# A change to a kernel

A Trainium2 kernel in Tile. Each change is traced through the code before it is run; then its result is given, and at the end why.

## The inputs

From the reference program:

~~~python
D_MODEL = 1024
BATCH = 1
SEQ = 512
DEPTH = 1
RET_HEADS = 8
RET_DK = 64
RET_DV = 128
DN_HEADS = 8
DN_DK = 128
DN_DV = 128
CHUNK = 128
SHORT_CONV = 4
FFN_CONV = 3
D_FF = 2816
ROPE_BASE = 10000.0
EPS = 1e-6
GN_EPS = 1e-5
RET_QK = RET_HEADS * RET_DK
RET_V = RET_HEADS * RET_DV
DN_QK = DN_HEADS * DN_DK
DN_V = DN_HEADS * DN_DV
SPLITS = (RET_QK, RET_QK, RET_V, RET_V, DN_QK, DN_QK, DN_V, DN_V, DN_HEADS, DN_HEADS, D_MODEL, D_MODEL)
D_IN = sum(SPLITS)
DN_CONV_CH = 2 * DN_QK + DN_V
kernel_name = "retention_gated_deltanet_convffn_hybrid"
_drawn_inputs = setup_inputs
def setup_inputs(seed: int = 0) -> dict:
    key = jax.random.key(seed)
    ks = jax.random.split(key, 20)
    f32 = jnp.float32
    nrm = lambda k, shape, s: jax.random.normal(k, shape, f32) * s
    dt = jnp.exp(jax.random.uniform(ks[6], (DEPTH, DN_HEADS), f32, np.log(1e-3), np.log(1e-1)))
    return {
        "x": jax.random.normal(ks[0], (BATCH, SEQ, D_MODEL), f32),
        "g_mix": 1.0 + nrm(ks[1], (DEPTH, D_MODEL), 0.05),
        "w_in": nrm(ks[2], (DEPTH, D_MODEL, D_IN), D_MODEL ** -0.5),
        "ret_norm_g": 1.0 + nrm(ks[3], (DEPTH, RET_V), 0.05),
        "dn_conv_w": nrm(ks[4], (DEPTH, SHORT_CONV, DN_CONV_CH), SHORT_CONV ** -0.5),
        "dn_a_log": jnp.log(jax.random.uniform(ks[5], (DEPTH, DN_HEADS), f32, 1.0, 16.0)),
        "dn_dt_bias": dt + jnp.log(-jnp.expm1(-dt)),
        "dn_norm_g": 1.0 + nrm(ks[7], (DEPTH, DN_DV), 0.05),
        "w_ret_br": nrm(ks[8], (DEPTH, RET_V, D_MODEL), RET_V ** -0.5),
        "w_dn_br": nrm(ks[9], (DEPTH, DN_V, D_MODEL), DN_V ** -0.5),
        "w_o": nrm(ks[10], (DEPTH, D_MODEL, D_MODEL), D_MODEL ** -0.5),
        "g_ffn": 1.0 + nrm(ks[11], (DEPTH, D_MODEL), 0.05),
        "w_up": nrm(ks[12], (DEPTH, D_MODEL, 2 * D_FF), D_MODEL ** -0.5),
        "ffn_conv_w": nrm(ks[13], (DEPTH, FFN_CONV, 2 * D_FF), FFN_CONV ** -0.5),
        "ffn_conv_b": nrm(ks[14], (DEPTH, 2 * D_FF), 0.01),
        "w_down": nrm(ks[15], (DEPTH, D_FF, D_MODEL), D_FF ** -0.5),
        "g_final": 1.0 + nrm(ks[16], (D_MODEL,), 0.05),
    }
def setup_inputs(seed=0):
    import zlib
    import numpy as np
    out = dict(_drawn_inputs(seed))
    spreads = {}
    factors = {'ret_norm_g': 3.634, 'dn_norm_g': 3.374, 'ffn_conv_b': 8.0}
    for name, (base, spread) in spreads.items():
        noise = np.random.default_rng([zlib.crc32(name.encode()), seed]).standard_normal(out[name].shape)
        drawn = base * np.exp(spread * noise) if base else spread * noise
        out[name] = __import__('jax').numpy.asarray(drawn.astype(out[name].dtype))
    for name, factor in factors.items():
        out[name] = (out[name] * factor).astype(out[name].dtype)
    return out
~~~

## The kernel

This version passes the check below.

~~~python
from contextlib import ExitStack
import numpy as np
import concourse.bacc as bacc
import concourse.bass as bass
import concourse.tile as tile
from concourse import bass_utils, mybir
F32 = mybir.dt.float32
F32R = mybir.dt.float32r
AF = mybir.ActivationFunctionType
ALU = mybir.AluOpType
PSUM = bass.MemoryType.PSUM
DRAM = bass.MemoryType.DRAM
P = 128
T = 512
D = 1024
NT = T // P
KT = D // P
H = 8
RDK = 64
DFF = 2816
NF = DFF // P
EPS = 1e-6
GN_EPS = 1e-5
DK_SCALE = 128 ** -0.5
RQ, RK, RV, RG, DQ, DK_, DV_, DZ, DB, GR, GD = (
    0, 512, 1024, 2048, 3072, 4096, 5120, 6144, 7168, 7184, 8208)
P_CW, P_RG, P_DG, P_FW, P_FB, P_BA, P_N = 0, 96, 104, 105, 237, 281, 409
C_ID, C_U, C_QD, C_VD, C_GC, C_RC, C_RS, C_N = 0, 128, 256, 768, 776, 780, 1036, 1292
def weight_blocks():
    b = []
    for h in range(H):
        b += [("c", "w_in", o + h * P) for o in (DK_, DQ, DV_)]
    for o in (RQ, RK, RV, RV + 512):
        b += [("r", "w_in", 2 * i, o) for i in range(4)]
    b += [("c", "w_in", DZ + c * P) for c in range(8)]
    b += [("c", "w_in", RG + c * P) for c in range(8)]
    for c in range(8):
        b += [("c", "w_in", GD + c * P), ("c", "w_in", GR + c * P),
              ("c", "w_dn_br", c * P), ("c", "w_ret_br", c * P)]
    for o in (0, 512):
        b += [("r", "w_o", 2 * i, o) for i in range(4)]
    for j in range(NF):
        b += [("c", "w_up", j * P), ("c", "w_up", DFF + j * P)]
    for o in (0, 512):
        b += [("r", "w_down", 2 * i, o) for i in range(NF // 2)]
    return b
BLOCKS = weight_blocks()
def body(nc, tc, ctx, io):
    vec, act, pe, pool, sp = nc.vector, nc.scalar, nc.tensor, nc.gpsimd, nc.sync
    const = ctx.enter_context(tc.tile_pool(name="const", bufs=1))
    heap = ctx.enter_context(tc.tile_pool(name="heap", bufs=1))
    wp = ctx.enter_context(tc.tile_pool(name="wp", bufs=1))
    mini = ctx.enter_context(tc.tile_pool(name="mini", bufs=1))
    psp = ctx.enter_context(tc.tile_pool(name="psp", bufs=8, space=PSUM))
    dram = ctx.enter_context(tc.tile_pool(name="dram", bufs=1, space=DRAM))
    mix = ExitStack()
    small = mix.enter_context(tc.tile_pool(name="small", bufs=1))
    late = []
    HEAP, HEAP2, RAWB, WB = 56, 20, 3, 4
    def S(name, dt=F32):
        return heap.tile([P, T], dt, name=name, tag="s", bufs=HEAP)
    def S2(name, dt=F32):
        return late[0].tile([P, T], dt, name=name, tag="s2", bufs=HEAP2)
    def s4(name, n=4, bufs=16):
        return mini.tile([P, n], F32, name=name, tag=f"n{n}", bufs=bufs)
    def PS(name):
        return psp.tile([P, T], F32, name=name, tag="ps")
    def v3(ap, n=4):
        return ap.rearrange("p (n f) -> p n f", n=n)
    def bc(ap, f=P):
        return ap.unsqueeze(2).to_broadcast([ap.shape[0], ap.shape[1], f])
    def ck(n, f=P):
        return slice(n * f, (n + 1) * f)
    clock = [0.0]
    tasks = []
    def spawn(gen, after=0.0):
        tasks.append([clock[0] + after, gen])
    def poll():
        for task in list(tasks):
            if task[0] <= clock[0]:
                try:
                    d = next(task[1])
                    task[0] = max(task[0], clock[0] - 1.0) + d
                except StopIteration:
                    tasks.remove(task)
    def passed(us):
        clock[0] += us
    def hold(cond):
        n = 0
        while not cond():
            passed(0.2)
            poll()
            n += 1
            assert n < 100000
    ready = {}
    traced = [0]
    def ensure(upto):
        while traced[0] <= min(upto, len(BLOCKS) - 1):
            i = traced[0]
            traced[0] += 1
            with tc.high_priority():
                raw = wp.tile([P, D], F32, name="wraw", tag="wraw", bufs=RAWB)
                sp.dma_start(raw, io["w"][i])
                hi = wp.tile([P, D], F32R, name="whi", tag="whi", bufs=WB)
                act.copy(hi, raw)
                lo = wp.tile([P, D], F32R, name="wlo", tag="wlo", bufs=WB)
                vec.tensor_tensor(lo, raw, hi.bitcast(F32), ALU.subtract)
            ready[i] = (hi, lo)
    cursor = [0]
    def take(kind):
        i = cursor[0]
        cursor[0] += 1
        assert BLOCKS[i][0] == kind
        ensure(i + WB)
        hi, lo = ready.pop(i)
        n = 8 if kind == "c" else 2
        return v3(hi, n), v3(lo, n)
    def mm3(ps, whi, wlo, xhi, xlo, start, stop):
        pe.matmul(ps, whi, xhi, start=start, stop=False)
        pe.matmul(ps, whi, xlo, start=False, stop=False)
        pe.matmul(ps, wlo, xhi, start=False, stop=stop)
    def dense_c(x, name):
        whi, wlo = take("c")
        ps = PS(name)
        for k in range(KT):
            mm3(ps, whi[:, k], wlo[:, k], x[0][k], x[1][k], k == 0, k == KT - 1)
            passed(0.65)
            poll()
        return ps
    def dense_r(pss, x, k0=0, nb=4, last=KT, done=None):
        for i in range(nb):
            whi, wlo = take("r")
            for t in range(NT):
                for kk in range(2):
                    k = k0 + 2 * i + kk
                    mm3(pss[t], x[0][k][:, ck(t)], x[1][k][:, ck(t)], whi[:, kk], wlo[:, kk],
                        k == 0, k == last - 1)
                    passed(0.65)
                if done and i == nb - 1:
                    spawn(done(t))
                poll()
    cst = const.tile([P, 256], F32, name="cst")
    cst2 = small.tile([P, C_N - 256], F32, name="cst2")
    prm = const.tile([P, P_N], F32, name="prm")
    ident = cst[:, C_ID:C_ID + P]
    umask = cst[:, C_U:C_U + P]
    ones = const.tile([P, P], F32, name="ones")
    vec.memset(ones, 1.0)
    mhalf = const.tile([P, 4], F32, name="mhalf")
    vec.memset(mhalf, -0.5)
    def rsqrt(out, ms):
        pool.tensor_tensor(out, ms, mhalf[:, :out.shape[1]], ALU.pow)
    def load_rows(src, n, S=S):
        g = [S(f"{n}{i}") for i in range(2)]
        for i in range(2):
            sp.dma_start(g[i], src[ck(i, T)].partition_broadcast(P))
        return g
    def row_scale(ssq):
        r = s4("rs", 2)
        vec.scalar_tensor_tensor(r[:, :1], ssq[:, :1], EPS, ssq[:, 1:], ALU.add, ALU.add)
        rsqrt(r[:, 1:], r[:, :1])
        return r[:, 1:]
    def half_ssq(ssq, i, half, junk):
        act.activation(junk, half, AF.Square, scale=1.0 / 32.0, accum_out=ssq[:, i:i + 1])
    def scale_rows(halves, rr, g, xs):
        for i in range(2):
            vec.scalar_tensor_tensor(xs[i], halves[i], rr, g[i], ALU.mult, ALU.mult)
    def split(dst_hi, dst_lo, src):
        act.copy(dst_hi, src)
        vec.tensor_tensor(dst_lo, src, dst_hi.bitcast(F32), ALU.subtract)
    def transpose4(src, name):
        pt = PS(name)
        for n in range(NT):
            pe.transpose(pt[:, ck(n)], src[:, ck(n)], ident)
        passed(0.43)
        return pt
    xv = io["x"].rearrange("(t p) d -> t p d", p=P)
    x_in = [[S(f"x{t}{i}") for i in range(2)] for t in range(NT)]
    for t in range(NT):
        for i in range(2):
            sp.dma_start(x_in[t][i], xv[t, :, ck(i, T)])
        if t == 0:
            gmix = load_rows(io["g_mix"], "gmix")
            sp.dma_start(cst, io["cst"][:, :256])
    sp.dma_start(prm, io["prm"])
    xs_all = []
    for t in range(NT):
        xs = [S(f"xs{t}{i}") for i in range(2)]
        ssq = s4("ssqx", 2)
        for i in range(2):
            half_ssq(ssq, i, x_in[t][i], xs[i])
        scale_rows(x_in[t], row_scale(ssq), gmix, xs)
        xs_all.append(xs)
    ensure(0)
    alog = const.tile([P, H], F32, name="alog")
    sp.dma_start(alog, io["dn_a_log"].partition_broadcast(P))
    dtb = const.tile([P, H], F32, name="dtb")
    sp.dma_start(dtb, io["dn_dt_bias"].partition_broadcast(P))
    ensure(1)
    sp.dma_start(cst2, io["cst"][:, 256:])
    ba_r = v3(prm[:, P_BA:P_BA + P], 8)
    ba_hi = const.tile([P, 8, 16], F32R, name="ba_hi")
    ba_lo = const.tile([P, 8, 16], F32R, name="ba_lo")
    split(ba_hi, ba_lo, ba_r)
    uhi = [S(f"uhi{k}", F32R) for k in range(KT)]
    ulo = [S(f"ulo{k}", F32R) for k in range(KT)]
    u = (uhi, ulo)
    for hf in range(2):
        for k2 in range(KT // 2):
            pt = PS("pt")
            for kk in range(2):
                k = 2 * k2 + kk
                for t in range(2):
                    pe.transpose(pt[:, ck(2 * kk + t)], xs_all[2 * hf + t][k // 4][:, ck(k % 4)], ident)
            for kk in range(2):
                k = 2 * k2 + kk
                split(uhi[k][:, ck(hf, 256)], ulo[k][:, ck(hf, 256)], pt[:, ck(kk, 256)])
    def t48(name):
        return const.tile([P, NT, H], F32, name=name)
    def hn(name):
        return const.tile([P, H, NT], F32, name=name)
    def flat(a):
        return a.rearrange("p h n -> p (h n)")
    beta, G, eG, egl, ekd = hn("beta"), hn("G"), hn("eG"), hn("egl"), hn("ekd")
    g_dram = dram.tile([32, P], F32, name="g_dram")
    e_dram = dram.tile([32, P], F32, name="e_dram")
    have = set()
    def decays(pba):
        ba_c = const.tile([16, T], F32, name="ba_c")
        act.copy(ba_c, pba[:16])
        yield 0.9
        pbt = PS("pbt")
        for t in range(NT):
            pe.transpose(pbt[:, ck(t, 16)], ba_c[:, ck(t)], ident[:16, :16])
        ba = const.tile([P, NT, 16], F32, name="ba")
        e = const.tile([P, NT, 16], F32, name="e")
        ea = const.tile([P, H], F32, name="ea")
        act.activation(ea, alog, AF.Exp)
        vec.tensor_copy(ba, pbt[:, :64].rearrange("p (t c) -> p t c", c=16))
        vec.tensor_tensor(ba[:, :, 8:], ba[:, :, 8:], dtb.unsqueeze(1).to_broadcast([P, NT, H]), ALU.add)
        vec.scalar_tensor_tensor(e, ba, -1.0, ba, ALU.mult, ALU.min)
        act.activation(e, e, AF.Exp)
        z, z2, pl = t48("z"), t48("z2"), t48("pl")
        ec = e[:, :, 8:]
        vec.tensor_scalar(z, ec, 2.0, None, ALU.add)
        vec.reciprocal(z, z)
        vec.tensor_tensor(z, z, ec, ALU.mult)
        vec.tensor_tensor(z2, z, z, ALU.mult)
        vec.tensor_scalar(pl, z2, 2.0 / 17.0, 2.0 / 15.0, ALU.mult, ALU.add)
        for m in (13, 11, 9, 7, 5, 3, 1):
            vec.tensor_tensor(pl, pl, z2, ALU.mult)
            vec.tensor_scalar(pl, pl, 2.0 / m, None, ALU.add)
        vec.tensor_tensor(pl, pl, z, ALU.mult)
        vec.scalar_tensor_tensor(pl, ba[:, :, 8:], 0.0, pl, ALU.max, ALU.add)
        gneg = hn("gneg")
        vec.scalar_tensor_tensor(gneg.rearrange("p h n -> p n h"), pl, -1.0,
                                 ea.unsqueeze(1).to_broadcast([P, NT, H]), ALU.mult, ALU.mult)
        num, den = t48("num"), t48("den")
        vec.scalar_tensor_tensor(num, ba[:, :, :8], 0.0, e[:, :, :8], ALU.is_ge, ALU.max)
        vec.tensor_scalar(den, e[:, :, :8], 1.0, None, ALU.add)
        vec.reciprocal(den, den)
        vec.tensor_tensor(beta.rearrange("p h n -> p n h"), num, den, ALU.mult)
        yield 6.0
        pg = PS("pg")
        pe.matmul(pg[:, :32], umask, flat(gneg), start=True, stop=True)
        pe.matmul(pg[:, 32:64], ones, flat(gneg), start=True, stop=True)
        gl = hn("gl")
        vec.tensor_copy(flat(G), pg[:, :32])
        vec.tensor_copy(flat(gl), pg[:, 32:64])
        vec.tensor_tensor(ekd, gl, G, ALU.subtract)
        act.activation(eG, G, AF.Exp)
        act.activation(egl, gl, AF.Exp)
        act.activation(ekd, ekd, AF.Exp)
        yield 1.5
        pgt = PS("pgt")
        pe.transpose(pgt[:32, :P], flat(G), ident)
        pe.transpose(pgt[:32, P:2 * P], flat(eG), ident)
        gt = const.tile([32, 2 * P], F32, name="gt")
        vec.tensor_copy(gt, pgt[:32, :2 * P])
        sp.dma_start(g_dram, gt[:, :P])
        sp.dma_start(e_dram, gt[:, P:])
        have.add("G")
    em, egb = {}, {}
    def row_of(d, h):
        return d[4 * h:4 * h + 4, :].rearrange("n f -> (n f)").partition_broadcast(P)
    def decay_tiles(hs):
        while "G" not in have:
            yield 0.3
        for h in hs:
            gb = S(f"gb{h}")
            sp.dma_start(gb, row_of(g_dram, h))
            for n in range(NT):
                vec.tensor_scalar(gb[:, ck(n)], gb[:, ck(n)], G[:, h, n:n + 1], None, ALU.subtract)
            vec.scalar_tensor_tensor(gb, gb, -1.0, gb, ALU.mult, ALU.min)
            act.activation(gb, gb, AF.Exp)
            em[h] = gb
            yield 0.0
    def conv_silu(ps, ci, name):
        w = prm[:, P_CW + 4 * ci:P_CW + 4 * ci + 4]
        acc = S(name)
        act.activation(acc, ps, AF.Identity, scale=w[:, 3:4])
        for j in (2, 1, 0):
            s = 3 - j
            vec.scalar_tensor_tensor(acc[:, s:], ps[:, :T - s], w[:, j:j + 1], acc[:, s:], ALU.mult, ALU.add)
        act.activation(acc, acc, AF.Silu)
        return acc
    GH = 4
    NS = GH * NT
    NP = 4 * NS
    tts = [small.tile([P, NT, P], F32, name=f"tt{i}") for i in range(GH)]
    tas = [small.tile([P, NT, 64], F32, name=f"ta{i}") for i in range(GH)]
    for tl in tts + tas:
        pool.memset(tl, 0.0)
    a_dram = [dram.tile([4, GH, NT, 32, 32], F32, name=f"a_dram{g}") for g in range(2)]
    x_dram = [dram.tile([4, GH, NT, 32, 32], F32, name=f"x_dram{g}") for g in range(2)]
    R32 = [ck(b, 32) for b in range(4)]
    heads = [dict(h=h, got=set()) for h in range(H)]
    def k_front(hd, ps):
        h = hd["h"]
        kT = hd["kT"] = conv_silu(ps, 8 + h, f"k{h}")
        yield 5.0
        pkk = PS("pkk")
        for n in range(NT):
            pe.matmul(pkk[:, ck(n)], kT[:, ck(n)], kT[:, ck(n)], start=True, stop=True)
        passed(0.87)
        A = hd["A"] = S(f"A{h}")
        ssk = s4("ssk")
        for n in range(NT):
            vec.scalar_tensor_tensor(A[:, ck(n)], pkk[:, ck(n)], 1.0, ident, ALU.mult, ALU.mult,
                                     accum_out=ssk[:, n:n + 1])
        vec.tensor_scalar(ssk, ssk, EPS, None, ALU.add)
        rk = s4("rk")
        rsqrt(rk, ssk)
        while h not in em:
            yield 0.3
        c1, c2, s = (mini.tile([P, 4], F32, name=n, tag=n, bufs=10) for n in ("c1", "c2", "sr"))
        vec.tensor_tensor(c1, beta[:, h], rk, ALU.mult)
        vec.tensor_tensor(s, c1, rk, ALU.mult)
        vec.scalar_tensor_tensor(c2, s, -1.0, eG[:, h], ALU.mult, ALU.mult)
        for n in range(NT):
            vec.scalar_tensor_tensor(A[:, ck(n)], pkk[:, ck(n)], s[:, n:n + 1], em[h][:, ck(n)], ALU.mult, ALU.mult)
        pool.affine_select(v3(em[h]), v3(em[h]), [[0, NT], [1, P]], ALU.is_ge, 0.0, base=0, channel_multiplier=-1)
        hd["c1"], hd["c2"] = c1, c2
        for b in range(4):
            sp.dma_start(a_dram[h // GH][b, h % GH].rearrange("n i j -> i n j"), v3(A)[R32[b], :, R32[b]])
        hd["got"].add("k")
    def q_front(hd, ps):
        h = hd["h"]
        gb = S(f"egb{h}")
        sp.dma_start(gb, row_of(e_dram, h))
        qT = hd["qT"] = conv_silu(ps, h, f"q{h}")
        yield 5.0
        pqt = transpose4(qT, "pqt")
        ssq = s4("ssqq")
        junk = S("junk")
        for n in range(NT):
            act.activation(junk[:, ck(n)], pqt[:, ck(n)], AF.Square, accum_out=ssq[:, n:n + 1])
        vec.tensor_scalar(ssq, ssq, EPS, None, ALU.add)
        rq = s4("rq")
        rsqrt(rq, ssq)
        rqs = hd["rqs"] = mini.tile([P, 4], F32, name="rqs", tag="rqs", bufs=10)
        vec.tensor_scalar(rqs, rq, DK_SCALE, None, ALU.mult)
        while "k" not in hd["got"]:
            yield 0.3
        pqk = PS("pqk")
        for n in range(NT):
            pe.matmul(pqk[:, ck(n)], hd["kT"][:, ck(n)], qT[:, ck(n)], start=True, stop=True)
        passed(0.87)
        hd["attn"] = em.pop(h)
        vec.tensor_tensor(hd["attn"], pqk, hd["attn"], ALU.mult)
        vec.tensor_tensor(qT, qT, gb, ALU.mult)
        hd["got"].add("q")
    def v_front(hd, ps):
        vT = conv_silu(ps, 16 + hd["h"], f"v{hd['h']}")
        yield 5.0
        while "k" not in hd["got"]:
            yield 0.3
        pvt = transpose4(vT, "pvt")
        hd["vtok"] = S(f"vtok{hd['h']}")
        vec.tensor_tensor(v3(hd["vtok"]), v3(pvt), bc(hd["c1"]), ALU.mult)
        hd["got"].add("v")
    def solve(g):
        group = heads[g * GH:(g + 1) * GH]
        while not all("k" in hd["got"] for hd in group):
            yield 0.3
        while g > 0 and not all("o" in hd["got"] for hd in heads[(g - 1) * GH:g * GH]):
            yield 0.3
        sa = [heap.tile([P, 32, 16], F32, name=f"sa{i}", tag="s", bufs=HEAP) for i in range(2)]
        adv = a_dram[g].rearrange("b h n i j -> (b h n) i j")
        for i in range(2):
            sp.dma_start(sa[i][:NP], adv[:, :, ck(i, 16)])
        xx = small.tile([P, 32, 32], F32, name="xx", tag="xx", bufs=1)
        tmp = small.tile([P, 32, 32], F32, name="xtmp", tag="xtmp", bufs=1)
        pool.memset(xx[:NP], 0.0)
        pool.memset(xx.rearrange("p a b -> p (a b)")[:NP, ::33], 1.0)
        yield 5.0
        for j in range(31):
            shp = [NP, j + 1, 31 - j]
            a = sa[j // 16][:NP, j + 1:, j % 16].unsqueeze(1).to_broadcast(shp)
            tv, xv_ = tmp[:NP, :j + 1, j + 1:], xx[:NP, :j + 1, j + 1:]
            vec.tensor_tensor(tv, a, xx[:NP, :j + 1, j:j + 1].to_broadcast(shp), ALU.mult)
            vec.tensor_tensor(xv_, xv_, tv, ALU.subtract)
            yield 0.6
        sp.dma_start(x_dram[g].rearrange("b h n i j -> (b h n) (i j)"), xx[:NP].rearrange("p a b -> p (a b)"))
        for i, hd in enumerate(group):
            for b in range(4):
                sp.dma_start(tts[i][R32[b], :, R32[b]], x_dram[g][b, i].rearrange("n j i -> j n i"))
        yield 5.5
        for i, hd in enumerate(group):
            spawn(solve_up(hd, i), i * 1.0)
    def solve_up(hd, i):
        tt, ta, A = tts[i], tas[i], v3(hd["A"])
        R = R32
        vec.transpose(ta[R[0], :, :32], tt[R[0], :, R[0]])
        vec.transpose(ta[R[1], :, 32:], tt[R[1], :, R[1]])
        vec.transpose(ta[R[2], :, :32], tt[R[2], :, R[2]])
        pm, pn = PS("pm0"), PS("pn0")
        for n in range(NT):
            c = ck(n, 32)
            pe.matmul(pm[:32, c], A[R[1], n, R[0]], tt[R[1], n, R[1]], start=True, stop=True)
            pe.matmul(pn[:32, c], A[R[3], n, R[2]], tt[R[3], n, R[3]], start=True, stop=True)
        passed(0.5)
        m1 = S("m1")
        vec.tensor_scalar(m1[R[0], :128], pm[:32, :128], -1.0, None, ALU.mult)
        vec.tensor_scalar(m1[R[2], :128], pn[:32, :128], -1.0, None, ALU.mult)
        yield 1.3
        pm, pn = PS("pm1"), PS("pn1")
        for n in range(NT):
            c = ck(n, 32)
            c2_ = slice(256 + n * 32, 288 + n * 32)
            pe.matmul(pm[:32, c], ta[R[0], n, :32], m1[R[0], c], start=True, stop=True)
            pe.matmul(pn[:32, c], ta[R[2], n, :32], m1[R[2], c], start=True, stop=True)
            pe.matmul(pm[:32, c2_], m1[R[0], c], ta[R[0], n, :32], start=True, stop=True)
        passed(0.7)
        act.copy(tt[R[0], :, R[1]], v3(pm[:32, :128]))
        act.copy(tt[R[2], :, R[3]], v3(pn[:32, :128]))
        act.copy(ta[R[1], :, :32], v3(pm[:32, 256:384]))
        yield 1.5
        pm = PS("pm2")
        for n in range(NT):
            pe.matmul(pm[:64, ck(n, 64)], A[64:, n, :64], tt[64:, n, 64:], start=True, stop=True)
        passed(0.45)
        vec.tensor_scalar(m1[:64, 128:384], pm[:64, :256], -1.0, None, ALU.mult)
        pkt = transpose4(hd["kT"], "pkt")
        hd["ktok"] = S(f"ktok{hd['h']}")
        vec.tensor_tensor(v3(hd["ktok"]), v3(pkt), bc(ekd[:, hd["h"]]), ALU.mult)
        yield 0.8
        pm = PS("pm3")
        for n in range(NT):
            pe.matmul(pm[:64, ck(n, 64)], ta[:64, n], m1[:64, 128 + n * 64:192 + n * 64], start=True, stop=True)
        passed(0.45)
        act.copy(tt[:64, :, 64:], v3(pm[:64, :256]))
        while not {"q", "v"} <= hd["got"]:
            yield 0.3
        yield 0.8
        yield from scan(hd, i)
    doT = {}
    def scan(hd, i):
        h = hd["h"]
        o = S(f"o{h}")
        ssqo = s4("ssqo")
        st = None
        for n in range(NT):
            c = ck(n)
            ps = v3(PS("psc"))
            R = hd["vtok"][:, c]
            if n > 0:
                pe.matmul(ps[:, 0], hd["kT"][:, c], st, start=True, stop=True)
                passed(0.22)
                R = small.tile([P, P], F32, name="R", tag="R", bufs=5)
                vec.scalar_tensor_tensor(R, ps[:, 0], hd["c2"][:, n:n + 1], hd["vtok"][:, c], ALU.mult, ALU.add)
                yield 0.6
            pe.matmul(ps[:, 1], tts[i][:, n], R, start=True, stop=True)
            passed(0.22)
            vn = small.tile([P, P], F32, name="vn", tag="vn", bufs=5)
            act.copy(vn, ps[:, 1])
            yield 0.6
            if n < NT - 1:
                pe.matmul(ps[:, 3], hd["ktok"][:, c], vn, start=True, stop=True)
            if n > 0:
                pe.matmul(ps[:, 2], hd["qT"][:, c], st, start=True, stop=False)
            pe.matmul(ps[:, 2], hd["attn"][:, c], vn, start=(n == 0), stop=True)
            passed(0.65)
            if n < NT - 1:
                sn = small.tile([P, P], F32, name="Sn", tag="Sn", bufs=8)
                if n == 0:
                    vec.tensor_copy(sn, ps[:, 3])
                else:
                    vec.scalar_tensor_tensor(sn, st, egl[:, h, n:n + 1], ps[:, 3], ALU.mult, ALU.add)
                st = sn
            act.activation(o[:, c], ps[:, 2], AF.Identity, scale=hd["rqs"][:, n:n + 1])
            junk = small.tile([P, P], F32, name="junk", tag="junk", bufs=2)
            act.activation(junk, o[:, c], AF.Square, accum_out=ssqo[:, n:n + 1])
            yield 0.6
        ms = s4("mso")
        vec.tensor_scalar(ms, ssqo, 1.0 / P, EPS, ALU.mult, ALU.add)
        r = s4("ro")
        rsqrt(r, ms)
        vec.tensor_tensor(v3(o), v3(o), bc(r), ALU.mult)
        hd["got"].add("o")
        yield 2.5
        pt = transpose4(o, "pot")
        d = S(f"doT{h}")
        act.activation(d, pt, AF.Identity, scale=prm[:, P_DG:P_DG + 1])
        doT[h] = d
        for key in ("kT", "qT", "A", "attn", "vtok", "ktok"):
            hd.pop(key)
    rc = cst2[:, C_RC - 256:C_RC].rearrange("p (t c) -> p t c", t=NT)
    rs = cst2[:, C_RS - 256:C_RS].rearrange("p (t c) -> p t c", t=NT)
    qdec = cst2[:, C_QD - 256:C_QD - 256 + T]
    vdec = cst2[:, C_VD - 256:C_VD - 248]
    gch = cst2[:, C_GC - 256:C_GC - 252]
    rqT, rkT, krot = [None] * NT, [None] * NT, [None] * NT
    rv = [[None, None] for _ in range(NT)]
    def rotary(ps, t, name):
        def hv(a):
            return a.rearrange("p (h c) -> p h c", c=64)
        x, y = S(name), S("roty")
        v, yv = hv(ps), hv(y)
        vec.tensor_tensor(hv(x), v, rc[:, t].unsqueeze(1).to_broadcast([P, 8, 64]), ALU.mult)
        vec.tensor_tensor(yv[:, :, :32], v[:, :, 32:], rs[:, t, :32].unsqueeze(1).to_broadcast([P, 8, 32]), ALU.mult)
        vec.tensor_tensor(yv[:, :, 32:], v[:, :, :32], rs[:, t, 32:].unsqueeze(1).to_broadcast([P, 8, 32]), ALU.mult)
        vec.tensor_tensor(x, x, y, ALU.add)
        return x
    def rq_front(pss):
        def done(t):
            x = rotary(pss[t], t, "qrot")
            yield 3.0
            pt = transpose4(x, "prqT")
            q = S(f"rqT{t}")
            vec.tensor_tensor(q, pt, qdec, ALU.mult)
            rqT[t] = v3(q)
        return done
    def rk_front(pss):
        def done(t):
            x = rotary(pss[t], t, f"krot{t}")
            yield 3.0
            pt = transpose4(x, "prkT")
            k = S(f"rkT{t}")
            act.copy(k, pt)
            rkT[t], krot[t] = v3(k), v3(x)
        return done
    def rv_front(c):
        def of(pss):
            def done(t):
                v = S(f"rv{t}{c}")
                vec.tensor_tensor(v3(v), v3(pss[t]), bc(vdec[:, 4 * c:4 * c + 4]), ALU.mult)
                rv[t][c] = v
                yield 0.0
            return done
        return of
    roT = {}
    states = {}
    def ret_scores(h):
        hp, e = divmod(h, 2)
        r = ck(e, 64)
        ps = PS("prs")
        for n in range(NT):
            pe.matmul(ps[:, ck(n)], rkT[n][r, hp], rqT[n][r, hp], start=True, stop=True)
        passed(0.87)
        sT = S("sT")
        vec.tensor_tensor(v3(sT), v3(ps), umask.unsqueeze(1).to_broadcast([P, NT, P]), ALU.mult)
        return sT
    def ret_state(hp):
        sts = states[hp] = [None]
        for n in range(NT - 1):
            vv = rv[n][hp // 2][:, slice((2 * hp % 4) * P, (2 * hp % 4 + 2) * P)]
            pk = PS("pkv")
            pe.matmul(pk[:, :256], krot[n][:, hp], vv, start=True, stop=True)
            passed(0.43)
            st = small.tile([P, P], F32, name="rS", tag="rS", bufs=7)
            for e in range(2):
                r = ck(e, 64)
                if n == 0:
                    vec.tensor_copy(st[r], pk[r, ck(e)])
                else:
                    vec.tensor_tensor(st[r], pk[r, ck(e)], sts[n][r], ALU.add)
            act.activation(st, st, AF.Identity, scale=gch[:, hp:hp + 1])
            sts.append(st)
            yield 0.4
    def ret_out(h, sT):
        hp, e = divmod(h, 2)
        r = ck(e, 64)
        po = PS("pro")
        st6 = small.tile([P, NT, 6], F32, name="st6", tag="st6", bufs=4)
        mv = small.tile([P, NT, 2], F32, name="mv", tag="mv", bufs=4)
        for n in range(NT):
            vv = rv[n][hp // 2][:, ck(h % 4)]
            pe.matmul(po[:, ck(n)], sT[:, ck(n)], vv, start=True, stop=(n == 0))
            if n > 0:
                pe.matmul(po[:, ck(n)], rqT[n][r, hp], states[hp][n][r], start=False, stop=True)
        passed(1.5)
        for n in range(NT):
            vec.bn_stats(st6[:, n], po[:, ck(n)])
        for n in range(NT):
            vec.bn_aggr(mv[:, n], st6[:, n])
        rr, var = s4("rgn"), s4("rvar")
        vec.tensor_scalar(var, mv[:, :, 1], GN_EPS, None, ALU.add)
        rsqrt(rr, var)
        ro = S("ro")
        for n in range(NT):
            vec.tensor_scalar(ro[:, ck(n)], po[:, ck(n)], mv[:, n, 0:1], rr[:, n:n + 1], ALU.subtract, ALU.mult)
        yield 4.0
        pt = transpose4(ro, "proT")
        d = S(f"roT{h}")
        act.activation(d, pt, AF.Identity, scale=prm[:, P_RG + h:P_RG + h + 1])
        roT[h] = d
    def ret_back():
        while any(a is None for a in (*rqT, *rkT, *(b for a in rv for b in a))):
            yield 0.3
        yield 1.0
        for hp in range(4):
            sTs = []
            for h in (2 * hp, 2 * hp + 1):
                sTs.append(ret_scores(h))
                yield 1.0
            yield from ret_state(hp)
            yield 0.5
            for h in (2 * hp, 2 * hp + 1):
                spawn(ret_out(h, sTs[h % 2]))
                yield 2.0
            yield 1.0
        for key in (rqT, rkT, krot, rv):
            key.clear()
    pba = PS("pba")
    for hf in range(2):
        for k in range(KT):
            c = ck(hf, 256)
            mm3(pba[:16, c], ba_hi[:, k], ba_lo[:, k], uhi[k][:, c], ulo[k][:, c], k == 0, k == KT - 1)
    spawn(decays(pba))
    spawn(decay_tiles(range(GH)), 10.0)
    for h, hd in enumerate(heads):
        if h == GH - 1:
            spawn(decay_tiles(range(GH, H)))
        for f, n in ((k_front, "pk"), (q_front, "pq"), (v_front, "pv")):
            ps = dense_c(u, n)
            spawn(f(hd, ps))
        if h % GH == GH - 1:
            spawn(solve(h // GH))
    for front in (rq_front, rk_front, rv_front(0), rv_front(1)):
        pss = [PS("pr") for _ in range(NT)]
        dense_r(pss, u, done=front(pss))
    spawn(ret_back())
    dd, rr_ = ([None] * 8, [None] * 8), ([None] * 8, [None] * 8)
    def gate_out(ps, c, src, x, name):
        sz = S("sz")
        act.activation(sz, ps, AF.Silu)
        while c not in src:
            yield 0.3
        vec.tensor_tensor(sz, sz, src.pop(c), ALU.mult)
        hi, lo = S(f"{name}h{c}", F32R), S(f"{name}l{c}", F32R)
        split(hi, lo, sz)
        x[0][c], x[1][c] = hi, lo
    for src, x, name in ((doT, dd, "dd"), (roT, rr_, "rr")):
        for c in range(8):
            spawn(gate_out(dense_c(u, "pz"), c, src, x, name))
    hold(lambda: not tasks)
    mix.close()
    late.append(ctx.enter_context(tc.tile_pool(name="heap2", bufs=1, reuse_waits="tile")))
    m = ([None] * 8, [None] * 8)
    def merge(c, sgs, pys):
        for sg, py in zip(sgs, pys):
            vec.tensor_tensor(sg, sg, py, ALU.mult)
        vec.tensor_tensor(sgs[0], sgs[0], sgs[1], ALU.add)
        hi, lo = S2(f"mh{c}", F32R), S2(f"ml{c}", F32R)
        split(hi, lo, sgs[0])
        m[0][c], m[1][c] = hi, lo
        yield 0.0
    for c in range(8):
        sgs, pys = [], []
        for _ in range(2):
            ps = dense_c(u, "pgate")
            sg = S2("sg")
            act.activation(sg, ps, AF.Sigmoid)
            sgs.append(sg)
        for x in (dd, rr_):
            pys.append(dense_c(x, "py"))
        spawn(merge(c, sgs, pys))
    hold(lambda: not tasks)
    gffn = load_rows(io["g_ffn"], "gffn")
    h1 = [[S(f"h1_{t}{i}") for i in range(2)] for t in range(NT)]
    for t in range(NT):
        for i in range(2):
            sp.dma_start(h1[t][i], xv[t, :, ck(i, T)])
    u2hi = [S(f"u2hi{k}", F32R) for k in range(KT)]
    u2lo = [S(f"u2lo{k}", F32R) for k in range(KT)]
    ssqs = [s4("ssq1", 2) for _ in range(NT)]
    def o_done(pss, i):
        def done(t):
            vec.tensor_tensor(h1[t][i], pss[t], h1[t][i], ALU.add)
            junk = S("junk")
            half_ssq(ssqs[t], i, h1[t][i], junk)
            if i == 0:
                return
            xs = [S("hs0"), S("hs1")]
            scale_rows(h1[t], row_scale(ssqs[t]), gffn, xs)
            yield 3.5
            for k4 in range(2):
                pt = transpose4(xs[k4], "pt")
                for kk in range(4):
                    k = 4 * k4 + kk
                    split(u2hi[k][:, ck(t)], u2lo[k][:, ck(t)], pt[:, ck(kk)])
        return done
    for i in range(2):
        pss = [PS("po") for _ in range(NT)]
        dense_r(pss, m, done=o_done(pss, i))
    hold(lambda: not tasks)
    u2 = (u2hi, u2lo)
    def ffn_conv(ps, ci):
        w = prm[:, P_FW + 3 * ci:P_FW + 3 * ci + 3]
        acc = S2("acc")
        act.activation(acc, ps, AF.Identity, scale=w[:, 2:3], bias=prm[:, P_FB + ci:P_FB + ci + 1])
        for j in (1, 0):
            s = 2 - j
            vec.scalar_tensor_tensor(acc[:, s:], ps[:, :T - s], w[:, j:j + 1], acc[:, s:], ALU.mult, ALU.add)
        return acc
    ahi, alo = [], []
    for j in range(NF):
        a = ffn_conv(dense_c(u2, "pa"), j)
        act.activation(a, a, AF.Silu)
        b = ffn_conv(dense_c(u2, "pb"), NF + j)
        vec.tensor_tensor(b, a, b, ALU.mult)
        SA = S if j < 15 else S2
        hi, lo = SA(f"ah{j}", F32R), SA(f"al{j}", F32R)
        split(hi, lo, b)
        ahi.append(hi)
        alo.append(lo)
    aa = (ahi, alo)
    gfin = load_rows(io["g_final"], "gfin")
    ov = io["out"].rearrange("(t p) d -> t p d", p=P)
    ssqf = [s4("ssqf", 2) for _ in range(NT)]
    def f_done(pss, i):
        def done(t):
            vec.tensor_tensor(h1[t][i], pss[t], h1[t][i], ALU.add)
            junk = S("junk")
            half_ssq(ssqf[t], i, h1[t][i], junk)
            if i == 0:
                return
            xs = [S("os0"), S("os1")]
            scale_rows(h1[t], row_scale(ssqf[t]), gfin, xs)
            for k in range(2):
                sp.dma_start(ov[t, :, ck(k, T)], xs[k])
            yield 0.0
        return done
    for i in range(2):
        pss = [PS("pd") for _ in range(NT)]
        dense_r(pss, aa, 0, NF // 2, NF, f_done(pss, i))
    hold(lambda: not tasks)
def constants():
    f8 = np.float64
    idx = np.arange(P, dtype=f8)
    c = np.zeros((P, C_N), np.float32)
    c[:, C_ID:C_ID + P] = np.eye(P)
    c[:, C_U:C_U + P] = idx[:, None] <= idx[None, :]
    gamma = 1.0 - 2.0 ** (-5.0 - np.arange(H, dtype=f8))
    qd = gamma[:, None] ** (idx[None, :] + 1.0) * RDK ** -0.5
    for hp in range(4):
        for e in range(2):
            c[64 * e:64 * e + 64, C_QD + hp * P:C_QD + (hp + 1) * P] = qd[2 * hp + e]
            c[64 * e:64 * e + 64, C_GC + hp] = gamma[2 * hp + e] ** P
    c[:, C_VD:C_VD + H] = gamma[None, :] ** -(idx[:, None] + 1.0)
    inv = (np.float32(10000.0) ** (-np.arange(0, RDK, 2, dtype=np.float32) / np.float32(RDK))).astype(np.float32)
    ang = (np.arange(T, dtype=np.float32)[:, None] * inv[None, :]).astype(f8)
    cos = np.concatenate([np.cos(ang)] * 2, 1).reshape(NT, P, RDK).transpose(1, 0, 2)
    sin = np.concatenate([-np.sin(ang), np.sin(ang)], 1).reshape(NT, P, RDK).transpose(1, 0, 2)
    c[:, C_RC:C_RC + 256] = cos.reshape(P, 256)
    c[:, C_RS:C_RS + 256] = sin.reshape(P, 256)
    return c
def pack_weights(ws):
    w = np.empty((len(BLOCKS), P, D), np.float32)
    for i, b in enumerate(BLOCKS):
        if b[0] == "c":
            m = ws[b[1]][:, b[2]:b[2] + P].reshape(KT, P, P)
        else:
            m = ws[b[1]][b[2] * P:(b[2] + 2) * P, b[3]:b[3] + 512].reshape(2, P, 512)
        w[i] = m.transpose(1, 0, 2).reshape(P, D)
    return w
def pack_params(dn_conv_w, ret_norm_g, dn_norm_g, ffn_conv_w, ffn_conv_b, w_in):
    p = np.empty((P, P_N), np.float32)
    p[:, P_CW:P_CW + 96] = dn_conv_w.T.reshape(24, P, 4).transpose(1, 0, 2).reshape(P, 96)
    p[:, P_RG:P_RG + 8] = ret_norm_g.reshape(8, P).T
    p[:, P_DG] = dn_norm_g
    p[:, P_FW:P_FW + 132] = ffn_conv_w.T.reshape(44, P, 3).transpose(1, 0, 2).reshape(P, 132)
    p[:, P_FB:P_FB + 44] = ffn_conv_b.reshape(44, P).T
    p[:, P_BA:P_BA + P] = w_in[:, DB:DB + 16].reshape(KT, P, 16).transpose(1, 0, 2).reshape(P, P)
    return p
def kernel(**inputs):
    a = {k: np.asarray(v) for k, v in inputs.items()}
    ws = {k: a[k][0] for k in ("w_in", "w_dn_br", "w_ret_br", "w_o", "w_up", "w_down")}
    arrays = {
        "x": np.ascontiguousarray(a["x"][0]),
        "w": pack_weights(ws),
        "prm": pack_params(a["dn_conv_w"][0], a["ret_norm_g"][0], a["dn_norm_g"][0],
                           a["ffn_conv_w"][0], a["ffn_conv_b"][0], ws["w_in"]),
        "cst": constants(),
        "g_mix": np.ascontiguousarray(a["g_mix"][0]),
        "g_ffn": np.ascontiguousarray(a["g_ffn"][0]),
        "g_final": np.ascontiguousarray(a["g_final"]),
        "dn_a_log": np.ascontiguousarray(a["dn_a_log"][0]),
        "dn_dt_bias": np.ascontiguousarray(a["dn_dt_bias"][0]),
    }
    nc = bacc.Bacc("TRN2", target_bir_lowering=False, num_devices=1)
    io = {k: nc.dram_tensor(k, v.shape, F32, kind="ExternalInput").ap() for k, v in arrays.items()}
    io["out"] = nc.dram_tensor("out", (T, D), F32, kind="ExternalOutput").ap()
    with tile.TileContext(nc) as tc:
        with ExitStack() as ctx:
            body(nc, tc, ctx, io)
    r = bass_utils.run_bass_kernel_spmd(nc, [arrays], core_ids=[0])
    return r.results[0]["out"].reshape(1, T, D)
~~~

## The check

Each version is built for the chip and then run in the instruction-level simulator with its race detector on. The run must end, and the outputs must be finite and agree with the reference within bounds. A version can fail by a data race, a semaphore race, a deadlock, NaN or inf, wrong values, a read of memory that it has not written, or a refusal by the build. The simulator fills memory that was never written with NaN and refuses most reads of bytes that still belong to an earlier tile. Tile gives a tile its slot at its first write; tiles of one tag take their slots in the order in which the code first writes them, while other ready work may be reordered; a deadlock over slots is found when the kernel is built.

## Change 1, to the kernel above

~~~diff
--- before.py
+++ after.py
@@ -56,7 +56,7 @@
     mix = ExitStack()
     small = mix.enter_context(tc.tile_pool(name="small", bufs=1))
     late = []
-    HEAP, HEAP2, RAWB, WB = 56, 20, 3, 4
+    HEAP, HEAP2, RAWB, WB = 62, 20, 3, 4
     def S(name, dt=F32):
         return heap.tile([P, T], dt, name=name, tag="s", bufs=HEAP)
     def S2(name, dt=F32):
@@ -98,20 +98,19 @@
         while traced[0] <= min(upto, len(BLOCKS) - 1):
             i = traced[0]
             traced[0] += 1
-            with tc.high_priority():
-                raw = wp.tile([P, D], F32, name="wraw", tag="wraw", bufs=RAWB)
-                sp.dma_start(raw, io["w"][i])
-                hi = wp.tile([P, D], F32R, name="whi", tag="whi", bufs=WB)
-                act.copy(hi, raw)
-                lo = wp.tile([P, D], F32R, name="wlo", tag="wlo", bufs=WB)
-                vec.tensor_tensor(lo, raw, hi.bitcast(F32), ALU.subtract)
+            raw = wp.tile([P, D], F32, name="wraw", tag="wraw", bufs=RAWB)
+            sp.dma_start(raw, io["w"][i])
+            hi = wp.tile([P, D], F32R, name="whi", tag="whi", bufs=WB)
+            act.copy(hi, raw)
+            lo = wp.tile([P, D], F32R, name="wlo", tag="wlo", bufs=WB)
+            vec.tensor_tensor(lo, raw, hi.bitcast(F32), ALU.subtract)
             ready[i] = (hi, lo)
     cursor = [0]
     def take(kind):
         i = cursor[0]
         cursor[0] += 1
         assert BLOCKS[i][0] == kind
-        ensure(i + WB)
+        ensure(i + WB - 1)
         hi, lo = ready.pop(i)
         n = 8 if kind == "c" else 2
         return v3(hi, n), v3(lo, n)
@@ -799,11 +798,13 @@
         "dn_a_log": np.ascontiguousarray(a["dn_a_log"][0]),
         "dn_dt_bias": np.ascontiguousarray(a["dn_dt_bias"][0]),
     }
-    nc = bacc.Bacc("TRN2", target_bir_lowering=False, num_devices=1)
+    nc = bacc.Bacc("TRN2", target_bir_lowering=False, num_devices=1, dynamic_dma_scratch_size=64)
     io = {k: nc.dram_tensor(k, v.shape, F32, kind="ExternalInput").ap() for k, v in arrays.items()}
     io["out"] = nc.dram_tensor("out", (T, D), F32, kind="ExternalOutput").ap()
     with tile.TileContext(nc) as tc:
         with ExitStack() as ctx:
+            ET = mybir.EngineType
+            ctx.enter_context(tc.manual_schedule(engines={ET.PE}))
             body(nc, tc, ctx, io)
     r = bass_utils.run_bass_kernel_spmd(nc, [arrays], core_ids=[0])
     return r.results[0]["out"].reshape(1, T, D)
~~~

### Trace

**Step 1. The diff, in order.**
- `HEAP` goes from 56 to 62: six more 2048-byte slots under tag `"s"`.
- `ensure` loses `tc.high_priority()`. Tags `wraw` (3), `whi` (4) and `wlo` (4) keep their counts.
- `take` looks ahead to block `i + WB - 1` instead of `i + WB`.
- `Bacc` gets `dynamic_dma_scratch_size=64`.
- `body` runs under `tc.manual_schedule(engines={ET.PE})`, so TensorE keeps the traced order. This touches every PSUM tile of tag `"ps"` (8 slots).

**Step 2. SBUF space, in bytes per partition (32-byte rounding).**
- heap: 62·2048 = 126976.
- wp: (3+4+4)·4096 = 45056.
- const: about 9472 (cst 1024, prm 1664, ba_c 2048, gt 1024, the rest small).
- mini: 512+512+960+320 = 2304.
- small: 4160+8192+4096+4096+4096+2560+2560+4096+1024+3584+384+128 = 38976.

The first phase totals 222784. After `mix.close()`, heap2 takes 20·2048 = 40960 in place of small, giving 224768. The Trainium skill gives 224 KiB = 229376 active, of which 16 KiB is descriptor scratch for GpSimd-issued DMAs. The old sum is 212480 against about 212,800, which agrees with a build that fits. Growth is 12288. A 64-byte scratch frees 16320, leaving about 4,400. The unit of 64 is not printed; bytes is the reading consistent with the larger heap.

**Step 3. Does anything need the scratch?** Every transfer is `sp.dma_start`. GpSimd runs only `tensor_tensor`, `memset` and `affine_select`. The Trainium skill states that the SBUF descriptor rings belong to the software path and that SP uses hardware generation. Nothing uses the removed area.

**Step 4. Weight slots.** `take` of block 0 traces up to block 3: hi tiles 0..3 fill four slots. At block i, block i+3 needs the slot of i-1, whose matmuls all precede in trace order. Raw i+3 needs raw i, whose last reader `vec.tensor_tensor(lo, raw, ...)` is already traced. At the end, `min(upto, len(BLOCKS) - 1)` clamps. `ready.pop(i)` always finds i. No block waits on a later matmul.

**Step 5. What does fixed TensorE order demand?** A traced matmul may wait only on things traced before it. If tile lifetimes counted in trace order never exceed the slot counts, program order itself is a valid schedule. The question is whether more than 8 PSUM tiles, or 62 heap tiles, are open at a trace point.

**Step 6. PSUM in the head loop.** The main loop holds the current `dense_c` tile, plus the previous one until its front runs at the next poll. `pkk` can stay open while `h not in em`; only head 0 nears this (kernel clock about 10, `decay_tiles` at 10). Group 0's scans hold at most four `psc`. `pqt`, `pqk` and `pvt` open and close inside one step. The count is 2+4+1 = 7. With three scans and `pm1`/`pn1`: 2+3+2 = 7.

**Step 7. PSUM in `dense_r`, the tight place.** `pss` holds 4, and there is one poll per t (16 per front, 64 in all). `solve(1)` starts at poll 1. After 5 µs, j=0 runs near poll 4; one j per poll puts j=30 near poll 34. The stores come near 35 and `solve_up` is spawned near 39. By the `passed` amounts, heads 0..2 of the group enter `scan` near poll 45 and the fourth near 46.
- Poll 45: 4 `pss` + 3 `psc` + the fourth's `pm3` = 8.
- Poll 46: 3 `pss` + 3 `psc` = 6.
- Polls 49 to 52: the last front opens 1, 2, 3, 4, beside at most 4 `psc`: 8.

**Step 8. Could a ninth tile open?** It needs a transient beside four scans and four `pss`. `prqT` and `prkT` come from fronts ending at polls 16 and 32 plus 3 µs, so they are over by about 35. `rv_front` opens no PSUM tile. `pot` comes at poll 56 or later, when the `psc` tiles are closing. `pm0`/`pn0` are a pair, but the fourth head lags by about one poll and is past them when the others scan. `pm2` is read before `pkt` is written, so that step needs one at a time. The 31 solve steps cannot go faster than one per poll, so the scans cannot slide back among the q and k transposes. The limit is reached but not passed.

**Step 9. Later PSUM.** `ret_out`, `ret_state` and `ret_scores` close their tiles before yielding. `merge` holds two `py` tiles plus the current one. `o_done` has 4 `pss` and one `pt` at a time. `f_done` opens none. All are under 8.

**Step 10. Heap slots in trace order.**
- Group 0 scan, head 6: u 16; group 0 (kT, qT, attn, vtok, ktok, o) 24; heads 4 and 5, 10; em 2; kT and A of head 6, 2. Total 54.
- Poll 48 of `dense_r`: u 16; `doT` 4; group 1, 24; rqT 4; rkT 4; krot 4; rv c=0, 4. Total 60.

The second exceeds the old 56, where TensorE was free to move; it fits in 62. `m1` and `A` are finished before rv appears. When rv c=1 arrives, the group has shrunk to its `doT` tiles: about 44.

**Step 11. Remaining heap phases.** Gates beside `ret_back`: u 16, dd 10, doT 3, retention inputs 16, roT 7, scratch about 4: at most 56, since these are not all open at once. The FFN: h1 8, u2 16, ah/al 30: 54. heap2: 16 plus 2 in `merge`, about 16 in the FFN, of 20. `mini` c2 and rqs reach about 8 of 10; `Sn` about 5 of 8; `R` and `vn` 4 of 5.

**Step 12. Data and order.** No operand, shape or arithmetic line changes. Tile still generates the cross-engine waits; fixed order on one engine removes none. Accumulation groups keep their `start`/`stop` order, and interleaved groups sit in other tiles, hence other banks. `psc` holds four column groups in one bank: while `ps[:, 2]` accumulates, no other start lands between its two matmuls, since they are adjacent in trace. The internals of `manual_schedule` are left out.

**Step 13. Weighing.** The candidate faults are a slot deadlock from fixed TensorE order and an SBUF overflow. The riskiest new wait is the eighth PSUM tile near poll 44, closed because `rv_front` takes no `PS`; beside it, 60 heap tiles are closed by `HEAP` = 62. Space closes with about 4,400 bytes to spare. The forecast is a pass, with the remaining doubt on the hand-timed polls.

Verdict before the run: it passes the check (chance of passing: 80 in 100).

### Result

The version passed the check.

## Why change 1 passed

A near version deadlocked:

~~~text
DeadlockException: Deadlock detected!
Tile o7_3204 (needed by I-3234, InstActivation from kernel.py::490) is waiting for a slot of tag 's' of pool 'heap' (bufs=56); all of that tag's slots are held by doT0_2118, doT1_2125, doT2_2158, doT3_2165, gb4_952, gb5_963, gb6_974, gb7_985, k4_1206, k5_1426, k6_1989, k7_2273, krot0_2744, krot1_2758, krot2_2772, ktok4_3057, ktok5_3070, ktok6_3083, ktok7_3137, o4_3151, o5_3157, o6_3163, q4_1290, q5_1521, q6_2169, q7_2341, rkT0_2791, rkT1_2798, rkT2_2829, rkT3_2844, rqT0_2583, rqT1_2590, rqT2_2621, rqT3_2636, rv00_3175, rv10_3210, uhi0_167, uhi1_168, uhi2_169, uhi3_170, uhi4_171, uhi5_172, uhi6 [cut]
[cut]
~~~

From that version to this one:

~~~diff
--- before.py
+++ after.py
@@ -57,5 +57,5 @@
     small = mix.enter_context(tc.tile_pool(name="small", bufs=1))
     late = []
-    HEAP, HEAP2, RAWB, WB = 56, 20, 3, 4
+    HEAP, HEAP2, RAWB, WB = 62, 20, 3, 4
     def S(name, dt=F32):
         return heap.tile([P, T], dt, name=name, tag="s", bufs=HEAP)
@@ -799,5 +799,5 @@
         "dn_dt_bias": np.ascontiguousarray(a["dn_dt_bias"][0]),
     }
-    nc = bacc.Bacc("TRN2", target_bir_lowering=False, num_devices=1)
+    nc = bacc.Bacc("TRN2", target_bir_lowering=False, num_devices=1, dynamic_dma_scratch_size=64)
     io = {k: nc.dram_tensor(k, v.shape, F32, kind="ExternalInput").ap() for k, v in arrays.items()}
     io["out"] = nc.dram_tensor("out", (T, D), F32, kind="ExternalOutput").ap()
~~~

The risk is the `"s"` tag while TensorE keeps traced order. The near version has the same fixed order and `HEAP` = 56, and its message names the point on the way to the peak: o7 waits while the tag is full. The printed holders ahead of `uhi0` are doT 4, gb 4, k 4, krot 3, ktok 4, o 3, q 4, rkT 4, rqT 4 and rv 2, which is 36. The list then starts on the `uhi` tiles and is cut at `uhi6`; the 16 `uhi`/`ulo` tiles in all and four `vtok` tiles, likely, make 56.

Group 1's tiles are freed by the scans' later matmuls (`vtok` by the `scalar_tensor_tensor` behind one), and the retention tiles by `ret_back`, traced later still. With TensorE fixed, those matmuls likely sit behind work that depends on o7, so no slot comes back. The freer TensorE order likely protected 56 in the original kernel.

`HEAP` = 62 admits o7 as the 57th tile and the two remaining c=0 `rv` tiles, at most 59. The second hunk pays for it: the late phase needs 224768 bytes, above the about 208 KiB of 229376 − 16384, and `dynamic_dma_scratch_size=64` makes room. All printed DMAs are `sp.dma_start`, which by the Trainium skill's DMA page do not use the software rings.

The code gives the counts, the message gives the full tag, and the stated slot rules decide the case.

On a chip. No chip run of this version is shown, and a pass in the simulator leaves that open.

The trace in hindsight. Step 10 decided it: it found the moment in `dense_r` that breaks 56 and fits 62. Its count is one high. "krot 4" is 3, because `ret_state` reads `krot[n]` only for `range(NT - 1)`, and the message lists no krot3; so "Total 60" for that point (written "Poll 48 of `dense_r`" and "60 heap tiles" in step 13) is 59. Step 11 carries the same slip: with the c=0 `rv` tiles already freed, "retention inputs 16" is rqT 4, rkT 4, krot 3 and rv 4, which is 15, so its sum of 56 is 55. The byte sums of step 2 recount correctly. Step 2 guessed the unit of the scratch size; the build passing settles that enough space is freed, though not the unit itself. Steps 7 and 8 rested on hand-timed polls; the pass settles that PSUM slots do not deadlock. Step 12 left the internals of `manual_schedule` unseen.

To carry over. When an engine's order is pinned to trace order, count the tiles of each tag open at every interleaving point of the traced tasks against `bufs`, and add up in bytes the space that any larger `bufs` takes.
